# Scheduling edges around the normaliser reciprocal and the value weighting, a queue change for the first query stores, and a new unit order for the first output-gate projection block

A Trainium2 kernel in Tile, reviewed for correctness before it was run.

## The reference

~~~python
import math
import jax
import jax.numpy as jnp
from jax import lax
import numpy as np
D_MODEL = 1024
BATCH = 1
SEQ = 4096
DEPTH = 1
MIX_WIDTH = D_MODEL
A_WIDTH = MIX_WIDTH // 2
A_HEADS = 4
A_HEAD_DIM = A_WIDTH // A_HEADS
CHUNK = 128
CONV_K = 5
B_WIDTH = MIX_WIDTH - A_WIDTH
B_HEAD_DIM = 64
B_Q_HEADS = B_WIDTH // B_HEAD_DIM
B_KV_HEADS = 2
Q_PER_KV = B_Q_HEADS // B_KV_HEADS
WINDOW = 128
BLOCK = 128
N_BUCKETS = 32
MAX_DISTANCE = 128
EPS = 1e-6
NEG_INF = -1e30
IN_COLS = (2 * A_WIDTH + A_WIDTH + A_WIDTH + A_WIDTH + 4 * A_HEADS
           + B_WIDTH + 2 * B_KV_HEADS * B_HEAD_DIM + B_WIDTH)
kernel_name = 'hybrid_mlstm_swa_parallel_heads'
def rms_norm(x, w):
    xf = x.astype(jnp.float32)
    y = xf * lax.rsqrt(jnp.mean(xf * xf, axis=-1, keepdims=True) + EPS)
    return (y * w.astype(jnp.float32)).astype(x.dtype)
def centred_depthwise_conv(u, w, b):
    ch = u.shape[-1]
    out = lax.conv_general_dilated(
        u, w[:, None, :].astype(u.dtype), window_strides=(1,),
        padding=[(CONV_K // 2, CONV_K // 2)],
        dimension_numbers=('NWC', 'WIO', 'NWC'), feature_group_count=ch)
    return out + b.astype(u.dtype)
def mlstm_one_direction(q, k, v, i_pre, f_pre):
    bsz, seqlen, nh, dh = q.shape
    nc = seqlen // CHUNK
    def chunks(t):
        return t.reshape(bsz, nc, CHUNK, nh, -1).transpose(1, 0, 3, 2, 4)
    def gchunks(t):
        return t.reshape(bsz, nc, CHUNK, nh).transpose(1, 0, 3, 2)
    qc, kc, vc = chunks(q), chunks(k) * (dh ** -0.5), chunks(v)
    lic = gchunks(i_pre)
    lfc = gchunks(jax.nn.log_sigmoid(f_pre))
    tril = jnp.tril(jnp.ones((CHUNK, CHUNK), dtype=bool))
    def step(carry, inp):
        C, n, m = carry
        qt, kt, vt, li, lf = inp
        b = jnp.cumsum(lf, axis=-1)
        dmat = jnp.where(tril, b[..., :, None] - b[..., None, :] + li[..., None, :], -jnp.inf)
        inter = m[..., None] + b
        m_t = jnp.maximum(inter, jnp.max(dmat, axis=-1))
        s = jnp.einsum('bhtd,bhsd->bhts', qt, kt) * jnp.exp(dmat - m_t[..., None])
        inter_w = jnp.exp(inter - m_t)
        num = (jnp.einsum('bhts,bhsd->bhtd', s, vt)
               + inter_w[..., None] * jnp.einsum('bhtk,bhkv->bhtv', qt, C))
        den = jnp.sum(s, axis=-1) + inter_w * jnp.einsum('bhtk,bhk->bht', qt, n)
        h = num / jnp.maximum(jnp.abs(den), jnp.exp(-m_t))[..., None]
        b_last = b[..., -1]
        w_log = b_last[..., None] - b + li
        m_new = jnp.maximum(m + b_last, jnp.max(w_log, axis=-1))
        decay = jnp.exp(m + b_last - m_new)
        w = jnp.exp(w_log - m_new[..., None])
        C = decay[..., None, None] * C + jnp.einsum('bhs,bhsk,bhsv->bhkv', w, kt, vt)
        n = decay[..., None] * n + jnp.einsum('bhs,bhsk->bhk', w, kt)
        return (C, n, m_new), h
    init = (jnp.zeros((bsz, nh, dh, dh), jnp.float32),
            jnp.zeros((bsz, nh, dh), jnp.float32),
            jnp.zeros((bsz, nh), jnp.float32))
    _, hs = lax.scan(step, init, (qc, kc, vc, lic, lfc))
    return hs.transpose(1, 0, 3, 2, 4).reshape(bsz, seqlen, nh, dh)
def t5_bucket(rel):
    nb = N_BUCKETS // 2
    max_exact = nb // 2
    ret = jnp.where(rel > 0, nb, 0)
    n = jnp.abs(rel)
    nf = jnp.maximum(n, 1).astype(jnp.float32)
    large = max_exact + (jnp.log(nf / max_exact) / math.log(MAX_DISTANCE / max_exact)
                         * (nb - max_exact)).astype(jnp.int32)
    large = jnp.minimum(large, nb - 1)
    return ret + jnp.where(n < max_exact, n, large)
def windowed_gqa(q, k, v, sink, rel_bias):
    bsz, seqlen = q.shape[:2]
    nb = seqlen // BLOCK
    qb = q.reshape(bsz, nb, BLOCK, B_KV_HEADS, Q_PER_KV, B_HEAD_DIM)
    def band(t):
        tb = t.reshape(bsz, nb, BLOCK, B_KV_HEADS, B_HEAD_DIM)
        tp = jnp.pad(tb, ((0, 0), (1, 1), (0, 0), (0, 0), (0, 0)))
        return jnp.concatenate([tp[:, :-2], tp[:, 1:-1], tp[:, 2:]], axis=2)
    kw, vw = band(k), band(v)
    scores = jnp.einsum('bnqhgd,bnkhd->bnhgqk', qb, kw) * (B_HEAD_DIM ** -0.5)
    q_off = jnp.arange(BLOCK)
    k_off = jnp.arange(3 * BLOCK) - BLOCK
    rel = k_off[None, :] - q_off[:, None]
    bias = rel_bias.astype(jnp.float32)[t5_bucket(rel)]
    bias = bias.transpose(2, 0, 1).reshape(B_KV_HEADS, Q_PER_KV, BLOCK, 3 * BLOCK)
    key_pos = jnp.arange(nb)[:, None] * BLOCK + k_off[None, :]
    key_ok = (key_pos >= 0) & (key_pos < seqlen)
    mask = (jnp.abs(rel) <= WINDOW)[None, :, :] & key_ok[:, None, :]
    scores = jnp.where(mask[None, :, None, None], scores + bias, NEG_INF)
    sink_l = sink.astype(jnp.float32).reshape(B_KV_HEADS, Q_PER_KV)[:, :, None]
    m = jnp.maximum(jnp.max(scores, axis=-1), sink_l)
    p = jnp.exp(scores - m[..., None])
    denom = jnp.sum(p, axis=-1) + jnp.exp(sink_l - m)
    out = jnp.einsum('bnhgqk,bnkhd->bnqhgd', p, vw) / denom.transpose(0, 1, 4, 2, 3)[..., None]
    return out.reshape(bsz, seqlen, B_Q_HEADS * B_HEAD_DIM)
def hybrid_layer(x, norm_w, w_in, conv_w, conv_b, gate_b, mhn_w, sink, rel_bias, w_out):
    bsz, seqlen, _ = x.shape
    hn = rms_norm(x, norm_w)
    proj = hn @ w_in.astype(hn.dtype)
    sizes = [2 * A_WIDTH, A_WIDTH, A_WIDTH, A_WIDTH, 4 * A_HEADS,
             B_WIDTH, B_KV_HEADS * B_HEAD_DIM, B_KV_HEADS * B_HEAD_DIM, B_WIDTH]
    cuts = [int(c) for c in np.cumsum(sizes)[:-1]]
    qk_a, v_a, o_a, z_a, g_a, q_b, k_b, v_b, z_b = jnp.split(proj, cuts, axis=-1)
    qk_a = jax.nn.silu(centred_depthwise_conv(qk_a, conv_w, conv_b))
    q_a, k_a = jnp.split(qk_a.astype(jnp.float32), 2, axis=-1)
    hs = (bsz, seqlen, A_HEADS, A_HEAD_DIM)
    q_a, k_a = q_a.reshape(hs), k_a.reshape(hs)
    v_a = v_a.astype(jnp.float32).reshape(hs)
    gates = g_a.astype(jnp.float32) + gate_b.astype(jnp.float32)
    i_f, i_b, f_f, f_b = jnp.split(gates, 4, axis=-1)
    h_fwd = mlstm_one_direction(q_a, k_a, v_a, i_f, f_f)
    h_bwd = jnp.flip(mlstm_one_direction(jnp.flip(q_a, 1), jnp.flip(k_a, 1), jnp.flip(v_a, 1),
                                         jnp.flip(i_b, 1), jnp.flip(f_b, 1)), 1)
    h = jax.nn.sigmoid(o_a.astype(jnp.float32)).reshape(hs) * (h_fwd + h_bwd)
    h = h * lax.rsqrt(jnp.mean(h * h, axis=-1, keepdims=True) + EPS)
    h = h * mhn_w.astype(jnp.float32).reshape(A_HEADS, A_HEAD_DIM)
    y_a = h.reshape(bsz, seqlen, A_WIDTH) * jax.nn.silu(z_a.astype(jnp.float32))
    qh = q_b.astype(jnp.float32).reshape(bsz, seqlen, B_Q_HEADS, B_HEAD_DIM)
    kh = k_b.astype(jnp.float32).reshape(bsz, seqlen, B_KV_HEADS, B_HEAD_DIM)
    vh = v_b.astype(jnp.float32).reshape(bsz, seqlen, B_KV_HEADS, B_HEAD_DIM)
    y_b = windowed_gqa(qh, kh, vh, sink, rel_bias) * jax.nn.silu(z_b.astype(jnp.float32))
    y = jnp.concatenate([y_a, y_b], axis=-1).astype(x.dtype)
    return x + y @ w_out.astype(x.dtype)
def setup_inputs(seed: int = 0) -> dict:
    key = jax.random.key(seed)
    ks = jax.random.split(key, 12)
    f32 = jnp.float32
    x = jax.random.normal(ks[0], (BATCH, SEQ, D_MODEL), f32)
    norm_w = 1.0 + 0.02 * jax.random.normal(ks[1], (DEPTH, D_MODEL), f32)
    w_in = jax.random.normal(ks[2], (DEPTH, D_MODEL, IN_COLS), f32) * (D_MODEL ** -0.5)
    conv_w = jax.random.normal(ks[3], (DEPTH, CONV_K, 2 * A_WIDTH), f32) * (CONV_K ** -0.5)
    conv_b = 0.02 * jax.random.normal(ks[4], (DEPTH, 2 * A_WIDTH), f32)
    ig_b = 0.1 * jax.random.normal(ks[5], (DEPTH, 2 * A_HEADS), f32)
    fg_b = (jnp.tile(jnp.linspace(3.0, 6.0, A_HEADS, dtype=f32), 2)[None, :]
            + 0.1 * jax.random.normal(ks[6], (DEPTH, 2 * A_HEADS), f32))
    gate_b = jnp.concatenate([ig_b, fg_b], axis=-1)
    mhn_w = 1.0 + 0.02 * jax.random.normal(ks[7], (DEPTH, A_WIDTH), f32)
    sink = 0.5 * jax.random.normal(ks[8], (DEPTH, B_Q_HEADS), f32)
    rel_bias = 0.5 * jax.random.normal(ks[9], (N_BUCKETS, B_Q_HEADS), f32)
    w_out = jax.random.normal(ks[10], (DEPTH, MIX_WIDTH, D_MODEL), f32) * (MIX_WIDTH ** -0.5)
    final_norm_w = 1.0 + 0.02 * jax.random.normal(ks[11], (D_MODEL,), f32)
    return {'x': x, 'norm_w': norm_w, 'w_in': w_in, 'conv_w': conv_w, 'conv_b': conv_b,
            'gate_b': gate_b, 'mhn_w': mhn_w, 'sink': sink, 'rel_bias': rel_bias,
            'w_out': w_out, 'final_norm_w': final_norm_w}
def reference(x, norm_w, w_in, conv_w, conv_b, gate_b, mhn_w, sink, rel_bias, w_out, final_norm_w):
    for layer in range(DEPTH):
        x = hybrid_layer(x, norm_w[layer], w_in[layer], conv_w[layer], conv_b[layer],
                         gate_b[layer], mhn_w[layer], sink[layer], rel_bias, w_out[layer])
    return rms_norm(x, final_norm_w)
_drawn_inputs = setup_inputs
def setup_inputs(seed=0):
    import zlib
    import numpy as np
    out = dict(_drawn_inputs(seed))
    spreads = {}
    factors = {'norm_w': 3.337,
     'conv_b': 46.183,
     'mhn_w': 23.536,
     'sink': 64.0,
     'rel_bias': 3.081,
     'final_norm_w': 8.004}
    for name, (base, spread) in spreads.items():
        noise = np.random.default_rng([zlib.crc32(name.encode()), seed]).standard_normal(out[name].shape)
        drawn = base * np.exp(spread * noise) if base else spread * noise
        out[name] = jnp.asarray(drawn.astype(out[name].dtype))
    for name, factor in factors.items():
        out[name] = (out[name] * factor).astype(out[name].dtype)
    return out
~~~

## The kernel before

This version passed the check below.

Parts that the change does not touch are left out, as marked.

~~~python
import math
from contextlib import ExitStack
import numpy as np
import concourse.bass as bass
import concourse.tile as tile
from concourse import mybir
from concourse.masks import make_identity
F32 = mybir.dt.float32
F32R = mybir.dt.float32r
BF16 = mybir.dt.bfloat16
AF = mybir.ActivationFunctionType
ALU = mybir.AluOpType
PSUM = bass.MemoryType.PSUM
DRAM = bass.MemoryType.DRAM
S = 4096
D = 1024
KT = 8
NH = 4
NCH = 32
EPS = 1e-6
BIG = 1e30
EV = 400
BUCKET_STARTS = [0, 1, 2, 3, 4, 5, 6, 7, 8, 12, 16, 23, 32, 46, 64, 91]
# ... lines 24 to 27 left out
def setup(nc, tc, A, es):
    c = Ctx()
    c.nc, c.tc, c.A, c.es = nc, tc, A, es
    c.cp = es.enter_context(tc.tile_pool(name="const", bufs=1))
    c.wp = es.enter_context(tc.tile_pool(name="wgt", bufs=12))
    c.xp = es.enter_context(tc.tile_pool(name="xbuf", bufs=14))
    dp = es.enter_context(tc.tile_pool(name="dram", bufs=1, space=DRAM))
    pp = []
    nb = {"pj": 3, "a": 2, "b": 2, "c": 1}
    c.ps = lambda tag, shape, name: pp[-1].tile(shape, F32, tag=tag, bufs=c.nb[tag], name=name)
    c.nb = nb
    c.psum_es = None
    def psum(nb):
# ... lines 41 to 44 left out
        pp.append(c.psum_es.enter_context(tc.tile_pool(name=f"psum{len(pp)}", bufs=1, space=PSUM, reuse_waits="tile")))
    c.psum = psum
    psum(nb)
    c.xT_d = dp.tile([KT // 2, 128, 4, S], F32, name="xT_d")
    c.at_d = dp.tile([NCH, 128, 512], F32, name="at_d")
    c.bv_d = dp.tile([8, 32, 512], F32, name="bv_d")
    c.m_d = dp.tile([2, NCH, NH, 128], F32, name="m_d")
    c.w_d = dp.tile([2, NCH, NH, 128], F32, name="w_d")
    c.q_d = dp.tile([NCH, 128, 512], F32, name="q_d")
    c.k_d = dp.tile([NCH, 128, 512], F32, name="k_d")
    c.kf_d = dp.tile([NCH, 128, 516], F32, name="kf_d")
    c.v_d = dp.tile([NCH, 128, 516], F32, name="v_d")
    c.cb_d = dp.tile([NCH, 128, 516], F32, name="cb_d")
    c.rs_d = dp.tile([16, 256], F32, name="rs_d")
    c.r_d = dp.tile([NCH, 2, 4, 128], F32, name="r_d")
    c.bt_d = dp.tile([4, 128, 2, 512], F32, name="bt_d")
    c.y_d = dp.tile([NCH, 128, KT, 128], F32, name="y_d")
    c.xo_d = dp.tile([NCH // 2, 2, 128, 4, 256], F32, name="xo_d")
    c.x0_d = dp.tile([2, 2, 128, 4, 256], F32, name="x0_d")
    c.wt_d = dp.tile([7, 2, 128, 2, 2, 512], F32, name="wt_d")
    c.ident = c.cp.tile([128, 128], F32, name="ident")
    make_identity(nc, c.ident)
    c.nw = c.cp.tile([128, KT], F32, name="nw")
    c.nhalf = c.cp.tile([128, 4], F32, name="nhalf")
    nc.gpsimd.memset(c.nhalf, -0.5)
    c.gbias = c.wp.tile([128, 512 + 4 * 320], F32, tag="w8", name="G")
    G = c.gbias[:, 0:512].rearrange("p (a b h n) -> p a b h n", a=2, b=2, h=NH)
    c.GI, c.GF = G[:, 0], G[:, 1]
    c.R = c.cp.tile([128, NCH, 2, 4], F32, name="R")
    return c
def xtile(c, shape, dt, name):
    return c.xp.tile(shape, dt, tag="x4", name=name)
def wtile(c, shape, name):
    return c.wp.tile(shape, F32R, tag="w8", name=name)
# ... lines 79 to 117 left out
def three_k(nc, out, ops, first, last):
    wh, wl, xh, xl = ops
    nc.tensor.matmul(out, wl, xh, start=first, stop=False)
    nc.tensor.matmul(out, wh, xl, start=False, stop=False)
    nc.tensor.matmul(out, wh, xh, start=False, stop=last)
def three(nc, out, pairs):
    for i, ops in enumerate(pairs):
        three_k(nc, out, ops, i == 0, i == len(pairs) - 1)
def pass1(c):
    nc, tc, A = c.nc, c.tc, c.A
    NB = 16
    with ExitStack() as es:
        wk = es.enter_context(tc.tile_pool(name="p1", bufs=1, reuse_waits="tile"))
# ... lines 131 to 136 left out
        SS, KEPT = {}, {}
# ... lines 138 to 142 left out
        def norm_now(b):
            for i in range(2):
                x = x_in[2 * b + i]
                ss = wk.tile([128, 2], F32, tag="ss", bufs=2, name=f"ss{b}_{i}")
                jk = wk.tile([128, D], BF16, tag="xf", bufs=2, name=f"jk{b}_{i}")
                nc.scalar.activation(jk, x, AF.Square, accum_out=ss[:, 0:1])
                rstd = wk.tile([128, 1], F32, name=f"rstd{b}_{i}")
# ... lines 150 to 153 left out
        def norm_both(b):
            norm_sq(b)
            ss, xs = SS.pop(b)
            with tc.high_priority(offset=EV):
                rstd = wk.tile([128, 2], F32, name=f"rstd{b}")
# ... lines 159 to 165 left out
        def norm_sq(b):
            ss = wk.tile([128, 2], F32, tag="ss", bufs=2, name=f"ss{b}")
            xs = [x_in[2 * b], x_in[2 * b + 1]]
            for i in range(2):
                jk = wk.tile([128, D], BF16, tag="xf", bufs=2, name=f"jk{b}_{i}")
                nc.scalar.activation(jk, xs[i], AF.Square, accum_out=ss[:, i:i + 1])
            SS[b] = ss, xs
        def norm_scale(b):
            ss, xs = SS.pop(b)
            rstd = wk.tile([128, 2], F32, name=f"rstd{b}")
# ... lines 176 to 180 left out
        RAW, RSB = {}, {}
        def load_rows(b):
            if b >= NB:
                return
            t = c.wp.tile([128, 2, D], F32, tag="w8", name=f"xr{b}")
# ... lines 186 to 195 left out
        def norm_rows(b, after=None):
# ... lines 197 to 201 left out
            rstd = wk.tile([128, 2], F32, tag="rstd", bufs=2, name=f"rstd{b}")
# ... lines 203 to 206 left out
        def spread(b):
            if b >= NB:
                return
            RSB[b] = wk.tile([128, 256], F32, tag="rsb", bufs=2, name=f"rsb{b}")
# ... lines 211 to 238 left out
        ohb = c.wp.tile([128, 1168], F32, tag="w8", name="ohb")
# ... lines 240 to 263 left out
        def small_loads():
            r = {}
            r["gb"] = wk.tile([128, 2, 2, 4], F32, name="gb")
            nc.sync.dma_start(r["gb"], A["gate_b"].partition_broadcast(128).rearrange("p (a b d) -> p a b d", a=2, b=2))
            sink = r["sink"] = wk.tile([128, 2, 2, 2], F32, name="sink")
# ... lines 269 to 271 left out
            r["nsink"] = wk.tile([128, 2, 2, 2], F32, name="nsink")
# ... lines 273 to 289 left out
        SB = [[wk.tile([128, 384], F32, name=f"s{h}_{i}") for i in range(6)] for h in range(2)]
# ... lines 291 to 294 left out
        c.NG = wk.tile([128, 2, NCH, 4], F32, name="NG")
        KK, Q, V, XT, ST = {}, {}, {}, {}, {}
        def att_a(sl, g):
# ... lines 298 to 307 left out
            if g == 0:
                st = wk.tile([128, 4], F32, tag="st", bufs=4, name=f"st{sl}")
# ... lines 310 to 336 left out
        PT, AB, OP = {}, {}, {}
# ... lines 338 to 348 left out
        def att_o(sl, i):
# ... lines 350 to 361 left out
            if kv == 0:
                AB[n] = wk.tile([128, 4, 128], F32, tag="ab", bufs=1, name=f"ab{n}")
# ... lines 364 to 373 left out
        def slot(sl):
            T = lambda i: (lambda: att_t(sl, i))
            O = lambda i: (lambda: att_o(sl - 1, i))
# ... lines 377 to 401 left out
        def kproj(b):
            R = {}
# ... lines 404 to 428 left out
        def vproj(b):
            R = {}
            def unit(i, k):
# ... lines 432 to 437 left out
                w = wkv[k][:, :, 128:272]
                nc.tensor.matmul(vp, xh[k][:, cs], w, start=(k == 0), stop=False)
                nc.tensor.matmul(vp[:, 0, :], xl[k][:, cs], w[:, 0, :], start=False, stop=(k == KT - 1))
                if k < KT - 1:
                    return
                vg = wk.tile([128, 144], F32, tag="vg", bufs=2, name=f"vg{n}")
# ... lines 444 to 446 left out
                vt = wk.tile([128, 2, 128], F32R, tag="v", bufs=7, name=f"v{n}")
# ... lines 448 to 458 left out
        def qproj(b):
            R = {}
            Q[b] = []
            def unit(m, k, j):
# ... lines 463 to 472 left out
                qt = wk.tile([128, 4, 2, 64], F32R, tag="q", bufs=6, name=f"q{b}_{m}")
# ... lines 474 to 486 left out
        def w2_stage(i):
# ... lines 488 to 490 left out
            W2S[i] = wk.tile([128, 512], F32, tag="xf", bufs=2, name=f"w2s{j}{k}")
# ... lines 492 to 527 left out
        norm_now(0)
        for i, (ks, u) in enumerate(zip(((0, 1, 2), (3,), (4, 5), (6, 7)), transposes(0))):
            with behind(c, LAST.get("cast")):
                for k in ks:
# ... lines 532 to 543 left out
        with behind(c, LAST["wq"]):
            pow1 = norm_both(1)
        with behind(c, pow1):
            run(vproj(0))
        load_x(2)
        bias_gather()
        with behind(c, LAST["scaled"]):
            nc.vector.tensor_scalar(nsink, sink, -1.0, None, ALU.mult)
        interleave(qproj(0), [lambda: None] * 2 + transposes(1))
        with behind(c, LAST["q"]):
            norm(2)
        with behind(c, LAST["gather"]):
            load_rows(3)
        norm_rows(3, LAST["q"])
        interleave(kproj(1) + vproj(1) + transposes(2), [(lambda g=g, s=s: att_a(s, g)) for s in range(2) for g in range(4)])
        c.w2 = []
        with behind(c, LAST["gather"]):
            for h in range(2):
                load_raw(3, h)
        spread(3)
        rsb3 = LAST["rsb"]
        for b in range(NB - 3):
            if b:
                spread(b + 3)
            with behind(c, rsb3 if b == 1 else None):
                load_rows(b + 4)
            s1 = slot(4 * b + 1)
            A1 = slot(4 * b) + [lambda: norm_rows(b + 4, LAST["act"])]
            A1 += s1[:5] + [lambda: scale_raw(b + 3)] + s1[5:]
            A2 = slot(4 * b + 2) + slot(4 * b + 3)
            interleave(qproj(b + 1), A1)
            f2, tu = kproj(b + 2) + vproj(b + 2), splits(b + 3)
            for p, u in zip((6,12,18,24,25)[::-1], tu[::-1]):
                f2.insert(p, u)
            interleave(f2, A2)
        w2_stage(0)
        c.x7 = XT
        pieces = []
        for sl in range(4 * (NB - 3), 4 * NB):
            pieces += slot(sl)
        pieces += [(lambda i=i: att_o(2 * NCH - 1, i)) for i in range(3)]
        hooks = [(2 + 6 * i, lambda i=i: w2_piece(i)) for i in range(16)]
        hooks += [(p, lambda i=i: gate1(c, wk, i)) for i, p in enumerate((52, 54, 55, 57, 58, 60, 64))]
        hooks.append((94, keep_first))
        hooks.sort(key=lambda h: h[0])
        hooks += [(100, lambda: gate2(c, wk)), (113, lambda: gate3(c, wk))]
        for p, f in hooks[::-1]:
            pieces.insert(p, f)
        fill = qproj(NB - 2) + kproj(NB - 1) + vproj(NB - 1) + qproj(NB - 1) + v2_units(range(31, 27, -1))
        interleave(fill, pieces)
        sinks()
def block_sums(eng, r):
    (a, d), (b, e) = [(x[:, :, 0:128], x[:, :, 128:256]) for x in r]
    eng.tensor_tensor(out=a, in0=a, in1=d, op=ALU.subtract)
    eng.tensor_tensor(out=d, in0=d, in1=e, op=ALU.add)
    eng.tensor_tensor(out=e, in0=e, in1=a, op=ALU.subtract)
    return eng.tensor_tensor(out=b, in0=b, in1=e, op=ALU.subtract)
def w2_split(c, w, st, k):
    s = c.nw[:, k:k + 1]
    c.nc.scalar.activation(w[:, k % 2, 0, :], st, AF.Copy, scale=s)
    c.nc.vector.scalar_tensor_tensor(w[:, k % 2, 1, :], st, s, f32(w[:, k % 2, 0, :]), ALU.mult, ALU.subtract)
def xview7(c, n, k):
    t = c.x7[n // 2][k // 2]
    cs = slice(2 + (n % 2) * 128, 130 + (n % 2) * 128)
    return t[:, k % 2, 0, cs], t[:, k % 2, 1, cs]
def gate1(c, wk, i):
    nc = c.nc
    f = c.GF.rearrange("p a h n -> p (a h n)")
    if i == 0:
        cw = c.cp.tile([128, 8, 5], F32, name="cw")
        cb = c.cp.tile([128, 8], F32, name="cb")
        for t, nm in ((cw, "conv_w"), (cb, "conv_b")):
            nc.sync.dma_start(t, c.A[nm])
            nc.gpsimd.tensor_scalar(t, t, 0.5, None, ALU.mult)
        c.cwb = cw, cb
        c.g1 = xtile(c, [128, 4, 256], F32, "g0")
    e, z, z2, p = [c.g1[:, i, :] for i in range(4)]
    if i == 0:
        nc.vector.scalar_tensor_tensor(e, f, -1.0, f, ALU.mult, ALU.max)
        nc.scalar.activation(e, e, AF.Exp, scale=-1.0)
        nc.vector.tensor_scalar(z, e, 2.0, None, ALU.add)
        return
    if i < 5:
        nc.vector.reciprocal(z[:, 64 * i - 64:64 * i], z[:, 64 * i - 64:64 * i])
        return
    if i == 5:
# ... lines 630 to 640 left out
    tri = c.tri = wk.tile([128, 2, 128], F32, tag="vg", bufs=2, name="tri")
# ... lines 642 to 648 left out
def gate2(c, wk):
# ... lines 650 to 659 left out
    cm = c0
    for out, src in ((cm[:, 0], a[:, 0]), (backwards(cm[:, 1]), backwards(a[:, 1]))):
        nc.vector.tensor_tensor_scan(out, src, src, -3.0e38, ALU.max, ALU.max)
    cl = c.cp.tile([128, 16], F32, name="cl")
    for i, src in enumerate((b[:, 0, 127:128], b[:, 1, 0:1], cm[:, 0, 127:128], cm[:, 1, 0:1])):
        nc.vector.tensor_copy(cl[:, i:i + 1], src)
    c.g = cl, cm, a, b
def gate3(c, wk):
    nc = c.nc
    cl, cm, a, b = c.g
    rp = c.ps("b", [1, 4, 128], "rp")
    for i in range(4):
        nc.tensor.transpose(rp[:, i, :], cl[:, i:i + 1], c.ident)
    rows = xtile(c, [1, 7, NH, NCH], F32, "rows")
    one = rows[:, 6].rearrange("p h n -> p (h n)")
    nc.vector.tensor_copy(rows[:, 0:4].rearrange("p a h n -> p (a h n)"), rp)
    ml = xtile(c, [1, 3, 2, NH, NCH], F32, "ml")
    nc.gpsimd.memset(ml[:, 1, :, :, 0:1], 0.0)
    nc.gpsimd.memset(rows[:, 4:6, :, 0:1], -3.0e38)
    nc.vector.tensor_copy(rows[:, 4:6, :, 1:], rows[:, 0:2, :, :NCH - 1])
    nc.vector.tensor_scalar(rows[:, 2:4, :, 0:1], rows[:, 2:4, :, 0:1], 0.0, None, ALU.max)
    nc.vector.tensor_tensor_scan(ml[:, 0].rearrange("p d h n -> p (d h n)"),
                                 rows[:, 4:6].rearrange("p d h n -> p (d h n)"),
                                 rows[:, 2:4].rearrange("p d h n -> p (d h n)"), 0.0, ALU.add, ALU.max)
    nc.vector.tensor_add(ml[:, 1, :, :, 1:], ml[:, 0, :, :, :NCH - 1], rows[:, 0:2, :, :NCH - 1])
    dec = ml[:, 2]
    nc.vector.tensor_sub(dec, ml[:, 1], ml[:, 0])
    nc.scalar.activation(dec, dec, AF.Exp)
    nc.gpsimd.memset(one, 1.0)
    c.g = cl, cm, a, b, ml, dec, one
def rnorm(c):
    nc = c.nc
    nc.vector.reciprocal(c.R, c.R)
    tp = c.ps("b", [128, 2, 128], "rtp")
    for i in range(2):
        nc.tensor.transpose(tp[:, i, :], c.R[:, 16 * i:16 * i + 16].rearrange("p n a g -> p (n a g)"), c.ident)
    rt = xtile(c, [128, 2, 128], F32, "rt")
    nc.scalar.copy(rt, tp)
    for i in range(2):
        nc.sync.dma_start(c.r_d[16 * i:16 * i + 16].rearrange("n a g q -> (n a g) q"), rt[:, i, :])
def gate4(c):
    nc = c.nc
    cl, cm, a, b, ml, dec, one = c.g
    mp = c.ps("b", [128, 4], "mp")
    for i in range(4):
        nc.tensor.matmul(mp[:, i:i + 1], ml[:, 1 - i // 2, i % 2].rearrange("p h n -> p (h n)"), one[:, 0:1],
                         start=True, stop=True)
    dp = c.ps("b", [128, 256], "dp")
    nc.tensor.matmul(dp, one, dec.rearrange("p a h n -> p (a h n)"), start=True, stop=True)
    c.decay = c.cp.tile([128, 2, NH, NCH], F32, name="decay")
    nc.vector.tensor_copy(c.decay.rearrange("p a h n -> p (a h n)"), dp)
    nc.vector.tensor_copy(cl[:, 4:8], mp)
    nc.vector.tensor_scalar(cl[:, 8:10], cl[:, 6:8], -1.0, None, ALU.mult)
    nc.gpsimd.memset(cl[:, 10:11], 0.5 * math.log(128.0))
    gm = xtile(c, [128, 4, 2, 128], F32, "gm")
    M, gt = gm[:, 3], gm
    for d in range(2):
        nc.vector.tensor_scalar(M[:, d, :], cm[:, d, :], cl[:, 4 + d:5 + d], None, ALU.max)
        for h in range(NH):
            nc.sync.dma_start(c.m_d[d, :, h, :], M[h * NCH:h * NCH + NCH, d, :])
        nc.scalar.activation(gt[:, 0, d, :], a[:, d, :], AF.Exp, bias=cl[:, 8 + d:9 + d])
        nc.scalar.activation(gt[:, 1, d, :], M[:, d, :], AF.Exp, bias=cl[:, 4 + d:5 + d], scale=-1.0)
        for h in range(NH):
            nc.sync.dma_start(c.w_d[d, :, h, :], gt[h * NCH:h * NCH + NCH, 1, d, :])
    nc.vector.tensor_add(gt[:, 2], b, M)
    nc.scalar.activation(gt[:, 2], gt[:, 2], AF.Exp, bias=cl[:, 10:11], scale=-1.0)
    c.g = a, gt
def gate5(c):
    nc = c.nc
    a, gt = c.g
    c.TM = c.cp.tile([128, 3, 2, 128], F32, name="TM")
# ... lines 731 to 755 left out
def pass2(c):
    nc, tc, A = c.nc, c.tc, c.A
    with ExitStack() as es:
# ... lines 759 to 774 left out
        CB, HL, XB = {NCH - 1: C0}, {}, {}
        c.late = {}
        VS, KTS, WV, KF, US = dict(c.v2), {}, {}, {}, {}
# ... lines 778 to 783 left out
        def sunit(i):
            T = {}
# ... lines 786 to 795 left out
        def wunit(z):
            t, g = divmod(z, 4)
            T = {}
# ... lines 799 to 820 left out
        def punit(b):
            T = {}
# ... lines 823 to 835 left out
        UNITS = [lambda z=z: wunit(z) for z in range(16)]
# ... lines 837 to 839 left out
        SIDE = {}
        def side(b):
# ... lines 842 to 847 left out
            for z, u in enumerate(SIDE[b][1]):
                for d, f in zip((0, 3, 4, 5), u):
                    if ((0, 0, 4, 6) if b > 3 else (0, 0, 3))[z] + d == t:
                        with behind(c, c.kfs):
# ... lines 852 to 870 left out
        def qkproj(b, m):
# ... lines 872 to 875 left out
            R = {}
            def unit(lo, hi, k, j):
                if lo == 0 and k == 0 and j == 0:
                    R["U"] = c.slot([128, 516], F32, f"U{b}_{m}")
                if k == 0 and j == 0:
                    R["p"] = c.ps("pj", [128, 512], f"up{b}_{m}_{lo}")
                up, U = R["p"], R["U"]
                xh, xl = xv(b, k, lo, hi)
                a, x = ((1, xh), (0, xl), (0, xh))[j]
                nc.tensor.matmul(up[:, 0:hi - lo], w[k // 2][:, k % 2, a, cs], x, start=(k == 0 and j == 0),
                                 stop=(k == KT - 1 and j == 2))
                if k < KT - 1 or j < 2:
                    return
                nc.scalar.copy(U[:, lo:hi], up[:, 0:hi - lo])
                if hi != parts[-1][1]:
                    return
                if m == 4 and b:
                    HL[b] = wk.tile([128, 8, 4], F32, tag="hl", bufs=2, name=f"hl{b}")
                if b == 7:
                    nc.gpsimd.memset(U[:, 514:516], 0.0)
                else:
                    nc.gpsimd.tensor_copy(U[:, 512:516], HL[b + 1][:, m, :])
                if b:
                    nc.gpsimd.tensor_copy(HL[b][:, m, :], U[:, 0:4])
                cm = (h + 4) if m >= 4 else h
                acc = c.slot([128, 512], F32, f"qk{b}_{m}")
                c.ucopy = nc.scalar.activation(acc, U[:, 0:512], AF.Identity, bias=cb[:, cm:cm + 1], scale=cw[:, cm, 0:1])
                for t in range(1, 5):
                    nc.vector.scalar_tensor_tensor(acc, U[:, t:t + 512], cw[:, cm, t:t + 1], acc, ALU.mult, ALU.add)
                def finish():
                    th = c.slot([128, 512], F32, f"th{b}_{m}")
                    c.qth = nc.scalar.activation(th, acc, AF.Tanh)
                    nc.vector.scalar_tensor_tensor(acc, th, 1.0, acc, ALU.add, ALU.mult)
                    dst = c.k_d if m >= 4 else c.q_d
                    nc.sync.dma_start(dst[4 * b:4 * b + 4, :, h * 128:h * 128 + 128].rearrange("n p t -> p n t"),
                                      acc.rearrange("p (n t) -> p n t", n=4))
                    if m >= 4:
                        KTS[b, h] = acc
                if m > 3 or m in (0, 3) and b:
                    c.late[m] = finish
                else:
                    finish()
            return [[[(lambda z=z: unit(*z)) for z in [(lo, hi, k, j) for j in range(3)]] for k in range(KT)]
                    for lo, hi in parts]
        def flat(parts):
            return [u for p in parts for k in p for u in k]
        def last_two(b):
            p2, p3 = qkproj(b, 2), qkproj(b, 3)
            out = flat(p2[:-1]) + flat(p3[:-1])
            for k in range(KT):
                out += p2[-1][k] + p3[-1][k]
                out.append(cost(0.0, lambda k=k: XB.setdefault(b - 1, []).append(load_xt(c, b - 1, 2, "xb", k))))
            return out
        def last_three():
            ps = [qkproj(7, m) for m in (1, 2, 3)]
            xb = lambda k: cost(0.0, lambda: XB.setdefault(6, []).append(load_xt(c, 6, 2, "xb", k)))
            out = [u for p in ps for u in flat(p[:-1])]
            out += [xb(k) for k in range(4)]
            for k in range(KT):
                out += [u for p in ps for u in p[-1][k]]
                if k % 2:
                    out.append(xb(4 + k // 2))
            return out
        def ktp(b, h):
            acc = KTS[b, h]
            tp = c.ps("b", [128, 4, 128], f"ktp{b}_{h}")
            for i in range(4):
# ... lines 943 to 946 left out
            KTS[b, h] = kt
        def weigh(n):
            wh = xtile(c, [128, NH, 2, 129], F32R, f"wvh{n}")
            wl = xtile(c, [128, NH, 2, 129], F32R, f"wvl{n}")
# ... lines 951 to 959 left out
        def kvmm(n, hh):
            b, i = n // 4, n % 4
            C = CB[n]
# ... lines 963 to 985 left out
        for b in range(7, -1, -1):
# ... lines 987 to 994 left out
                    c.late[3]()
            if b == 0:
                assert not UNITS
                def weights(i):
                    for j in range(2):
                        opweights(c, i, j)
                weights(0)
                weights(1)
                for i in range(4):
                    c.whole(0, i)
                    for u in flat(qkproj(0, i)):
                        u()
                weights(2)
                weights(3)
            for m in range(4, 8):
                us = flat(qkproj(b, m))
                for i, u in enumerate(us):
                    u()
                    if i % 12 == 11:
                        side(b)
                if m > 4:
                    c.late[m - 1]()
                if b == 7 and m in (5, 6):
                    w2q((0, 1) if m == 5 else (2, 3))
                if b == 7 and m == 6:
                    gate4(c)
                    rnorm(c)
            n3 = 4 * b + 3
            if b < 7:
                weigh(n3)
            def kvp(n, hh):
                if hh == 0 and n > n3 - 3:
                    weigh(n - 1)
                kvmm(n, hh)
            at = [((8, 16, 28, 38)[h] / 96, lambda h=h, b=b: ktp(b, h)) for h in range(NH)]
            at.append((17 / 96, lambda: c.late[7]()))
            if b:
                at.append((39 / 96, lambda: c.late[0]()))
            k0 = 44 if b == 7 else 34
            at += [((k0 + (96 - k0) * (4 * (n3 - n) + hh) / 16) / 96, lambda n=n, hh=hh: kvp(n, hh))
                   for n in range(n3, n3 - 4, -1) for hh in range(NH)]
            if b == 0:
                weights(4)
                c.whole(0, 4)
                weights(5)
                fill = take(c, 72)
                at = [(min(96 * p / 72, 1) if p < 0.4 else (38 + 34 * (p * 96 - 34) / 62) / 72, f) for p, f in at]
                at.append((0.6, lambda: load_scan(c, 0, ("k", "q"))))
                at.append((0.8, lambda: load_scan(c, 0, ("e", "w"))))
            else:
                fill = flat(qkproj(b, 0))
                if b == 7:
                    fill.append(cost(0.0, lambda: (gate5(c), weigh(n3))))
                fill += last_three() if b == 7 else flat(qkproj(b, 1)) + last_two(b)
            place(fill, at)
def opweights(c, i, j, pool=None):
    nc = c.nc
    if pool is None:
        w = wtile(c, [128, 2, 2, 512], f"wt{i}_{j}")
        nc.sync.dma_start(f32(w), c.wt_d[WORD[i], j])
        c.wt[i] += [[w[:, k, a, :] for a in range(2)] for k in range(2)]
        return
    for k in range(2):
        r = []
        for a in range(2):
# ... lines 1060 to 1063 left out
WORD = (0, 1, 2, 3, 5, 4, 6)
OPT = ((0, 0), (3, 1), (2, 1), (2, 0), (3, 0), (1, 0), (1, 1))
# ... lines 1066 to 1100 left out
def gate_stream(c):
    nc = c.nc
    OPS, RAW = {}, {}
# ... lines 1104 to 1120 left out
    def pair(j):
        def small(tag, bufs, name):
            return c.slot([128, NH, 128], F32, name)
        P = {}
# ... lines 1125 to 1174 left out
                    f(m, t)
        out = []
        for i in range(7):
            us = [(lambda z=(i, k, a): mm(*z)) for k in range(4) for a in range(3)]
            us.insert(4, cost(0.0, lambda i=i: ahead(i)))
            out += us
        return out
    first, second = pair(0), pair(1)
    a, b = len(first) - 13, 39
    out = first[:a] + second[:b] + first[a:] + second[b:]
    for j in range(2, NCH // 2):
        out += pair(j)
    c.stream, c.whole = out, whole
def take(c, n):
    out = []
    while n and c.stream:
        u = c.stream.pop(0)
        n -= getattr(u, "cost", 1.0) > 0
        out.append(u)
    return out
def zunits(c, tiles, b, pairs=True):
    nc = c.nc
    wb = c.w3
    xT = c.XZ
    R, nxt = {}, []
    def unit(pr, k, i):
        if k == 0:
            R[i] = c.ps("pj", [128, 512], f"zbp{b}_{2 * pr + i}")
        ps = R[i]
        g = 2 * pr + i
        w = wb[k // 2][:, k % 2, :, g * 128:g * 128 + 128]
        three_k(nc, ps, (w[:, 0, :], w[:, 1, :], xT[k][:, 0, :], xT[k][:, 1, :]), k == 0, k == KT - 1)
        if pr and i and b < 7:
            nxt.append(load_xt(c, b + 1, 0, "xc", k))
            c.XZ = nxt
        if k < KT - 1:
            return
        t, at = tiles(f"{b}_{g}")
        nc.sync.dma_start(at, c.at_d[4 * b:4 * b + 4, :, g * 128:g * 128 + 128].rearrange("n p t -> p n t"))
        tv = t.rearrange("p n t -> p (n t)")
        nc.scalar.activation(tv, ps, AF.Tanh, scale=0.5)
        nc.vector.scalar_tensor_tensor(tv, tv, 1.0, ps, ALU.add, ALU.mult)
        nc.vector.tensor_mul(tv, tv, at.rearrange("p n t -> p (n t)"))
        nc.gpsimd.dma_start(c.y_d[4 * b:4 * b + 4, :, 4 + g, :].rearrange("n p t -> p n t"), t)
    if pairs:
        seq = [(pr, k, i) for pr in range(2) for k in range(KT) for i in range(2)]
    else:
        seq = [(pr, k, i) for pr in range(2) for i in range(2) for k in range(KT)]
    return [(lambda z=z: unit(*z)) for z in seq]
def pass3(c):
    nc, tc, A = c.nc, c.tc, c.A
    with ExitStack() as es:
        wk = c.p23
        c.psum({"pj": 3, "n": 2, "c": 1})
        Ls, OZ, TZ, HS, NUM, FIN = c.Ls, c.OZ, c.TZ, {}, {}, {}
        def small(tag, bufs, name):
            return c.slot([128, NH, 128], F32, name)
        c.small = small
        def load(n, names):
            load_scan(c, n, names)
        def zweights(j):
            w = wtile(c, [128, 2, 2, 512], f"w3_{j}")
            load_split(c, w[:, :, 0, :], w[:, :, 1, :], win_src(c, 2 * j, 2, 2560, 512), 2 * j, 2, 512, f"w3s{j}")
            c.w3.append(w)
        def decays(n):
# ... lines 1240 to 1250 left out
        def scores(n):
            L = Ls[n]
# ... lines 1253 to 1258 left out
        def state(n):
            CN, CC = Ls[n + 1]["cc"], Ls[n]["cc"]
# ... lines 1261 to 1268 left out
        def heads(n, h):
            L, C = Ls[n], Ls[n]["cc"]
# ... lines 1271 to 1274 left out
            for d in range(2):
                out = num[:, i, d * 129:d * 129 + 129]
                nc.tensor.matmul(out, L["w"][:, d, h, :], C[:, h, d, :], start=True, stop=False)
                nc.tensor.matmul(out, L["e"][:, d, h, :], L["v"][:, h, :], start=False, stop=True)
            if i == 0:
                return
# ... lines 1281 to 1284 left out
            r = wk.tile([128, 2, 2], F32, tag="r", bufs=2, name=f"r{n}_{g}")
            den = num[:, :, 0:258].rearrange("p h (a d) -> p h a d", a=2)[:, :, :, 128]
            nc.vector.scalar_tensor_tensor(r, den, -1.0, tmpair(c, 2, n, g), ALU.mult, ALU.max)
            nc.vector.tensor_max(r, r, den)
            nc.vector.reciprocal(r, r)
            for z in range(2):
                u = hs[:, 2 * g + z, :]
                nc.scalar.activation(u, num[:, z, 0:128], AF.Copy, scale=r[:, z, 0:1])
                nc.vector.scalar_tensor_tensor(u, num[:, z, 129:257], r[:, z, 1:2], u, ALU.mult, ALU.add)
            if g == 0:
                return
            to, zs = OZ["o", n], OZ["z", n]
            nc.vector.scalar_tensor_tensor(hs, to, 1.0, hs, ALU.add, ALU.mult)
            ss = wk.tile([128, NH], F32, tag="ss", bufs=2, name=f"ss3_{n}")
            jk = wk.tile([128, 128], BF16, tag="jk", bufs=1, name=f"jk3_{n}")
# ... lines 1300 to 1303 left out
            def last():
                for h in range(NH):
                    nc.vector.scalar_tensor_tensor(hs[:, h, :], hs[:, h, :], ss[:, h:h + 1], zs[:, h, :],
                                                   ALU.mult, ALU.mult)
            FIN[n] = last
# ... lines 1309 to 1315 left out
            nc.gpsimd.dma_start(c.y_d[n][:, 0:4, :], ya)
        wk.tile([128, 128], BF16, tag="jk", bufs=1, name="jk3")
        decays(0)
        for u in take(c, 4):
            u()
        with behind(c, c.rawd):
            load(1, ("e", "w", "k", "q"))
        scores(0)
        for j in range(2):
            opweights(c, 6, j, True)
        with behind(c, c.em):
            weigh_q(0)
            weigh_q(1)
        for u in take(c, 8):
            u()
        def ztiles(nm):
            return [small("oz", 6, f"{g}z{nm}") for g in "ab"]
        zs = []
        for n in range(NCH):
            m = n + 1
            if n:
                load(m, ("w", "cc"))
            if m < NCH:
                with behind(c, c.em):
                    state(n)
            with behind(c, c.rawd if n == 0 else None):
                load(n + 2, ("e",))
                if n == 0:
                    load(2, ("q",))
            fill = take(c, 42)
            if n == NCH - 2:
                c.XZ = xz = []
                zs = zunits(c, ztiles, 0)
                fill += [cost(0.0, lambda k=k: xz.append(load_xt(c, 0, 0, "xc", k))) for k in range(KT)] + zs[:12]
                zs = zs[12:]
            if m == NCH:
                fill = zs
            pieces = [lambda: decays(m), lambda: None]
            pieces += [(lambda h=h: heads(n, h)) for h in range(NH)]
            pieces.insert(4, lambda: load(m, ("v",)) if n else None)
            pieces.append(lambda: (load(n + 2, ("kf",)), weigh_q(m) if m > 1 else None))
            if n:
                pieces.append(lambda: yout(n - 1))
            if m < NCH:
                def ends():
                    with behind(c, c.em):
                        FIN.pop(n)()
                pieces.append(lambda: (scores(m), load(n + 2, ("k",)), load(n + 3, ("q",))))
                pieces.append(ends)
            else:
                pieces += [lambda: FIN.pop(n)()] + [lambda: None] * 5 + [lambda: yout(n)] + [lambda: None] * 2
            if n == NCH - 3:
                for at, i in ((1, 0), (5, 1), (8, 2)):
                    pieces.insert(at, lambda i=i: zweights(i))
            if n == NCH - 2:
                pieces.insert(1, lambda: zweights(3))
            interleave(fill, pieces)
def out_prep(c, wk, t):
    nc, A = c.nc, c.A
    st = [xtile(c, [128, D], F32, f"wos{t}_{i}") for i in range(2)]
    for i in range(2):
        r = (t + 4 * i) * 128
        nc.sync.dma_start(st[i], A["w_out"][r:r + 128, :])
        nc.scalar.activation(st[i], st[i], AF.Copy, scale=c.ws[:, t:t + 1] if i == 0 else 0.5)
    b11, b12, b21, b22 = st[0][:, 0:512], st[0][:, 512:], st[1][:, 0:512], st[1][:, 512:]
    tt = [wk.tile([128, 2, 512], F32, tag="t", bufs=2, name=f"wot{t}_{i}") for i in range(2)]
# ... lines 1382 to 1395 left out
def out_split(c, wk, i, t, src):
    nc = c.nc
    if t % 2 == 0:
        if i == 0:
            w = wk.tile([128, 2, 2, 512], F32R, tag="wx", bufs=2, name=f"wo{i}_{t}")
# ... lines 1401 to 1406 left out
class OutPair:
# ... lines 1408 to 1427 left out
    def rows(self):
        c, wk, j = self.c, self.wk, self.j
        self.u = wk.tile([128, 512], F32, tag="u", bufs=1, name=f"u{j}")
        for n in (2 * j, 2 * j + 1):
            if self.xl:
                c.XR[n] = xtile(c, [128, D], F32, f"xr{n}")
            else:
                c.XR[n] = wk.tile([128, D], F32, tag="x", bufs=4, name=f"xr{n}")
# ... lines 1436 to 1440 left out
    def prep(self, i):
# ... lines 1442 to 1444 left out
        if i in (1, 4):
            self.s = wk.tile([128, 2, 4, 128], F32, tag="t", bufs=2, name=f"s{j}_{i}")
# ... lines 1447 to 1524 left out
def tail(c):
    nc, tc, A = c.nc, c.tc, c.A
    c.psum({"pj": 8})
    with ExitStack() as es:
        wk = es.enter_context(tc.tile_pool(name="p4", bufs=1, reuse_waits="tile"))
        c.w4 = [[] for _ in range(7)]
        c.act = None
        c.ws = wk.tile([128, 4], F32, name="ws")
        nc.sync.dma_start(c.ws, A["mhn"])
        nc.gpsimd.tensor_scalar(c.ws, c.ws, 0.5, None, ALU.mult)
        def ztiles(nm):
            t = wk.tile([128, 2, 4, 128], F32, tag="x", bufs=4, name="zb" + nm)
            return t[:, 0], t[:, 1]
        fnw = wk.tile([128, D], F32, name="fnw")
        nc.sync.dma_start(fnw, A["fnw"].partition_broadcast(128))
        for b in range(1, 8):
            u = zunits(c, ztiles, b)
            for f in u[:10]:
                f()
# ... lines 1544 to 1554 left out
        def square(n):
            x = c.XR.pop(n)
            ss = wk.tile([128, 1], F32, tag="ss", bufs=2, name=f"ss4_{n}")
            jk = wk.tile([128, D], BF16, tag="jk", bufs=1, name=f"jk4_{n}")
# ... lines 1559 to 1575 left out
        LAST = {}
        def finish_last(n, i):
            x = c.XR[n]
            if i == 0:
                LAST["ss"] = wk.tile([128, 6], F32, name="ss_last")
            ss = LAST["ss"]
            jk = wk.tile([128, D], BF16, tag="jk", bufs=1, name=f"jk_last{i}")
# ... lines 1583 to 1626 left out
def body(nc, tc, A):
    with ExitStack() as es:
# ... lines 1629 to 1633 left out
        with tc.manual_schedule(engines={mybir.EngineType.PE}):
            pass1(c)
            with ExitStack() as es2:
                c.p23 = es2.enter_context(tc.tile_pool(name="p23", bufs=1, reuse_waits="tile"))
                c.slot = lambda shape, dt, name: c.p23.tile(shape, dt, tag="s", bufs=20, name=name)
                c.carry = lambda name: c.p23.tile([128, NH, 129], F32, tag="kc", bufs=4, name=name)
# ... lines 1640 to 1669 left out
def kernel(**inputs):
    import concourse.bacc as bacc
    from concourse.bass_utils import run_bass_kernel_spmd
    nc = bacc.Bacc("TRN2", target_bir_lowering=False, num_devices=1)
    arrays, A = {}, {}
    for name, a in host(**inputs).items():
        arrays[name] = a
        A[name] = nc.dram_tensor(name, a.shape, mybir.dt.from_np(a.dtype), kind="ExternalInput").ap()
    A["out"] = nc.dram_tensor("out", (S, D), F32, kind="ExternalOutput").ap()
# ... lines 1679 to 1683 left out
~~~

## The change

The edit tunes overlap without changing the arithmetic. The reciprocal in `rnorm` and the last block's `weigh` calls are queued behind work that matters more on their engines, and the first query stores leave the sync queue for the gpsimd queue. Block 0 of the z projection now finishes one PSUM group before it starts the next, so its epilogues spread over the end of pass 3. The prefetch of block 1's x tiles moves to the third group, so that the loads are issued earlier.

~~~diff
--- before.py
+++ after.py
@@ -572,9 +572,9 @@
             A1 += s1[:5] + [lambda: scale_raw(b + 3)] + s1[5:]
             A2 = slot(4 * b + 2) + slot(4 * b + 3)
             interleave(qproj(b + 1), A1)
             f2, tu = kproj(b + 2) + vproj(b + 2), splits(b + 3)
-            for p, u in zip((6,12,18,24,25)[::-1], tu[::-1]):
+            for p, u in zip((6, 12, 18, 24, 25)[::-1], tu[::-1]):
                 f2.insert(p, u)
             interleave(f2, A2)
         w2_stage(0)
         c.x7 = XT
@@ -590,8 +590,9 @@
         for p, f in hooks[::-1]:
             pieces.insert(p, f)
         fill = qproj(NB - 2) + kproj(NB - 1) + vproj(NB - 1) + qproj(NB - 1) + v2_units(range(31, 27, -1))
         interleave(fill, pieces)
+        c.abv = LAST["abv"]
         sinks()
 def block_sums(eng, r):
     (a, d), (b, e) = [(x[:, :, 0:128], x[:, :, 128:256]) for x in r]
     eng.tensor_tensor(out=a, in0=a, in1=d, op=ALU.subtract)
@@ -688,9 +689,10 @@
     nc.gpsimd.memset(one, 1.0)
     c.g = cl, cm, a, b, ml, dec, one
 def rnorm(c):
     nc = c.nc
-    nc.vector.reciprocal(c.R, c.R)
+    with behind(c, c.abv):
+        nc.vector.reciprocal(c.R, c.R)
     tp = c.ps("b", [128, 2, 128], "rtp")
     for i in range(2):
         nc.tensor.transpose(tp[:, i, :], c.R[:, 16 * i:16 * i + 16].rearrange("p n a g -> p (n a g)"), c.ident)
     rt = xtile(c, [128, 2, 128], F32, "rt")
@@ -906,9 +908,10 @@
                     th = c.slot([128, 512], F32, f"th{b}_{m}")
                     c.qth = nc.scalar.activation(th, acc, AF.Tanh)
                     nc.vector.scalar_tensor_tensor(acc, th, 1.0, acc, ALU.add, ALU.mult)
                     dst = c.k_d if m >= 4 else c.q_d
-                    nc.sync.dma_start(dst[4 * b:4 * b + 4, :, h * 128:h * 128 + 128].rearrange("n p t -> p n t"),
+                    q = nc.gpsimd if b == 7 and m < 4 else nc.sync
+                    q.dma_start(dst[4 * b:4 * b + 4, :, h * 128:h * 128 + 128].rearrange("n p t -> p n t"),
                                       acc.rearrange("p (n t) -> p n t", n=4))
                     if m >= 4:
                         KTS[b, h] = acc
                 if m > 3 or m in (0, 3) and b:
@@ -1023,9 +1026,10 @@
             if b < 7:
                 weigh(n3)
             def kvp(n, hh):
                 if hh == 0 and n > n3 - 3:
-                    weigh(n - 1)
+                    with behind(c, None if b else c.kta), behind(c, None if b else c.ktv):
+                        weigh(n - 1)
                 kvmm(n, hh)
             at = [((8, 16, 28, 38)[h] / 96, lambda h=h, b=b: ktp(b, h)) for h in range(NH)]
             at.append((17 / 96, lambda: c.late[7]()))
             if b:
@@ -1203,9 +1207,9 @@
         ps = R[i]
         g = 2 * pr + i
         w = wb[k // 2][:, k % 2, :, g * 128:g * 128 + 128]
         three_k(nc, ps, (w[:, 0, :], w[:, 1, :], xT[k][:, 0, :], xT[k][:, 1, :]), k == 0, k == KT - 1)
-        if pr and i and b < 7:
+        if pr and i == int(pairs) and b < 7:
             nxt.append(load_xt(c, b + 1, 0, "xc", k))
             c.XZ = nxt
         if k < KT - 1:
             return
@@ -1344,9 +1348,9 @@
                     load(2, ("q",))
             fill = take(c, 42)
             if n == NCH - 2:
                 c.XZ = xz = []
-                zs = zunits(c, ztiles, 0)
+                zs = zunits(c, ztiles, 0, False)
                 fill += [cost(0.0, lambda k=k: xz.append(load_xt(c, 0, 0, "xc", k))) for k in range(KT)] + zs[:12]
                 zs = zs[12:]
             if m == NCH:
                 fill = zs
~~~

## The check

The check is the build for the chip, then a run in the instruction-level simulator with its race detector on. The run must end, and the outputs must be finite and agree with the reference within bounds. The ways it can end:

A. it passes
B. a data race: two accesses to the same memory (SBUF, PSUM or DRAM) that nothing orders, a PSUM bank conflict among them
C. a semaphore race: a wait that different increments can meet, or an increment or clear that is not ordered with a wait and can change what the wait sees
D. deadlock or hang: instructions wait on each other for ever, whether the build finds the cycle, the simulator stops, or the run times out
E. NaN or inf turns up in an output or on the way
F. wrong values: finite, but they differ from the reference by more than the check allows
G. a read of memory that was never written or still holds another tile's data, or an access out of bounds
H. the build refuses the kernel: no space, an operand or instruction that the hardware rules do not allow, or a check of the builder such as low-precision accumulation
I. the chip stops the program with an error

## The review, before the run

**Prefetch in `zunits`, the riskiest part.** With `pairs=False` the order is (pr, i, k). `i == int(pairs)` therefore fires at pr=1, i=0, eight units before the last read of `xT[k]` at pr=1, i=1. The new load gets a new tile, and the units hold `xT = c.XZ`, bound when `zunits` was called. Rebinding `c.XZ = nxt` does not redirect the i=1 reads. All eight k values append, so block 1 finds a full list. With `pairs=True` the condition is still i==1, so the tail is unchanged.

**Slots for those loads.** `xbuf` has 14 slots. If `load_xt` draws from it, eight old and eight new tiles do not fit together. The late loads then wait for the i=1 matmuls, which read only old x tiles and `w3`. That is a wait without a cycle.

**List indices at trace time.** The stream has 16 pairs of 7·12 = 84 costed units, 1344 in all. Pass 2 takes 72, the start of pass 3 takes 4 and 8, and 30 trips of 42 use the remaining 1260. At n=30 the fill is therefore eight zero-cost loads and `zs[:12]`. Those twelve are now g=0 with k=0..7 and g=1 with k=0..3, where before they stopped at k=5.

So `wb[3]` is first needed at unit 6 of 12. `zweights(3)` is piece 1 of 12 at n=30, so it runs before that unit. The eight `xz.append` entries precede every `zs` unit.

**PE order at n=30, the least trusted place.** Unit 6 now makes PE wait for `w3_3` at about the point of `heads(30, 2)`. If the staging of `w3_3` needed an `xbuf` slot freed only by later heads, the build would find a cycle.

My count, inferring that e and w are `xbuf` tiles because L["w"] and L["e"] are 4 KB each: e30, e31, w30, w31, eight xc tiles and one staging tile make 13 of 14. The stream's raw tiles are gone by then. It fits, but narrowly, and `load_split` and `load_scan` are not shown.

**`s` slots (20).** The g=0 epilogue now takes `at` and `t` during n=30. The loads for n+2 and n+3 have ended and the stream's operands are gone, so pressure is below steady state. Both tiles free themselves after the multiply and the store.

**PSUM.** Three `pj` banks now hold one growing group at a time instead of two. Each group opens with start at k=0 and closes at k=7. Each has its own 512-column bank, so the Trainium skill's PSUM page on one start clearing another group's bits raises no problem. A later `pj` tile reuses g=0's bank after the tanh and the `scalar_tensor_tensor`, and neither needs `at`.

**Query stores on gpsimd.** `q` is local to `finish`, and `b` and `m` come from the closure, also for the deferred m=0 and m=3. Both sides are F32. The same access shape already goes out on gpsimd for `y_d`. The readers of `q_d` and the reuse of `acc` get tracked dependencies whichever queue issues. The Trainium skill's DMA page says queues share the same engines and that order comes from completion semaphores, which the framework emits.

**Ordering edges.** `behind(c, None)` is already used (`rsb3 if b == 1 else None`). `c.kta` and `c.ktv` are evaluated only at b=0, after `ktp` has run for earlier blocks and for heads 0 to 2 of this one. Each edge points to an instruction traced earlier. PE keeps program order, so the transposes that feed those copies precede `kvmm`, and no cycle appears.

`c.abv` is set at the end of pass 1, before `sinks()` and long before `rnorm` at b=7, m=6. The edge adds to the data dependencies on `c.R` and removes none.

**Names.** `LAST["abv"]`, `c.kta` and `c.ktv` are not assigned in any shown line. The hunk offsets account for every changed line, so they must already be set in omitted code. A missing one would stop the build.

**Numerics.** The matmul order inside each group, the operands and the epilogue are identical, and no new memory is read.

Chances: A 80, B 4, C 1, D 7, E 1, F 2, G 1, H 4, I 0.

Forecast: A.

## The result

The version deadlocked.

~~~text
DeadlockException: Deadlock detected!
Tile w3s3_18731 (needed by I-18732, InstDMACopy from kernel.py::81) is waiting for a slot of tag 'x4' of pool 'xbuf' (bufs=14); all of that tag's slots are held by CC30_18511, CC31_18690, E30_18352, E31_18517, W30_18508, W31_18687, xc0_0_18696, xc0_1_18698, xc0_2_18700, xc0_3_18702, xc0_4_18704, xc0_5_18706, xc0_6_18708, xc0_7_18710.
If the tiles on a line above must be live at the same time, raise bufs= for their tag or give some of them another tag.
  line 1683, in kernel: with tile.TileContext(nc, schedule_with_timeline_sim=True) as tc:
~~~

## The repair

A later version passed the same check. Against the failing version:

~~~diff
--- before.py
+++ after.py
@@ -1202,19 +1202,19 @@
     xT = c.XZ
     R, nxt = {}, []
     def unit(pr, k, i):
         if k == 0:
             R[i] = c.ps("pj", [128, 512], f"zbp{b}_{2 * pr + i}")
         ps = R[i]
         g = 2 * pr + i
         w = wb[k // 2][:, k % 2, :, g * 128:g * 128 + 128]
         three_k(nc, ps, (w[:, 0, :], w[:, 1, :], xT[k][:, 0, :], xT[k][:, 1, :]), k == 0, k == KT - 1)
-        if pr and i == int(pairs) and b < 7:
+        if pr and i and b < 7:
             nxt.append(load_xt(c, b + 1, 0, "xc", k))
             c.XZ = nxt
         if k < KT - 1:
             return
         t, at = tiles(f"{b}_{g}")
         nc.sync.dma_start(at, c.at_d[4 * b:4 * b + 4, :, g * 128:g * 128 + 128].rearrange("n p t -> p n t"))
         tv = t.rearrange("p n t -> p (n t)")
         nc.scalar.activation(tv, ps, AF.Tanh, scale=0.5)
         nc.vector.scalar_tensor_tensor(tv, tv, 1.0, ps, ALU.add, ALU.mult)
@@ -1343,19 +1343,19 @@
                 with behind(c, c.em):
                     state(n)
             with behind(c, c.rawd if n == 0 else None):
                 load(n + 2, ("e",))
                 if n == 0:
                     load(2, ("q",))
             fill = take(c, 42)
             if n == NCH - 2:
                 c.XZ = xz = []
-                zs = zunits(c, ztiles, 0, False)
+                zs = zunits(c, ztiles, 0)
                 fill += [cost(0.0, lambda k=k: xz.append(load_xt(c, 0, 0, "xc", k))) for k in range(KT)] + zs[:12]
                 zs = zs[12:]
             if m == NCH:
                 fill = zs
             pieces = [lambda: decays(m), lambda: None]
             pieces += [(lambda h=h: heads(n, h)) for h in range(NH)]
             pieces.insert(4, lambda: load(m, ("v",)) if n else None)
             pieces.append(lambda: (load(n + 2, ("kf",)), weigh_q(m) if m > 1 else None))
             if n:
~~~

## Which parts matter

Each of these was run through the same check:

- only the part of the repair at lines 1211 to 1211 (from `if pr and i == int(pairs) and b < 7:`) of the failing version: deadlocked, as before
- only the part of the repair at lines 1352 to 1352 (from `zs = zunits(c, ztiles, 0, False)`) of the failing version: passed the check

## Why

The cause is the reordered block-0 projection, `zs = zunits(c, ztiles, 0, False)`, together with the unchanged slice `zs[:12]`. It brings the first use of the last weight tile forward, to a point where that tile's staging buffer cannot yet have a slot.

**Slots of `x4` at trip n = 30, in code order.**
- E30 comes from `load(n + 2, ("e",))` at n = 28.
- W30 and CC30 come from `load(m, ("w", "cc"))` at n = 29, and E31 from the `e` load of the same trip.
- W31 and CC31 come from `load(m, ("w", "cc"))` at n = 30.
- xc0_0 to xc0_7 come from the eight zero-cost loads at the head of `fill`.

That is 6 + 8 = 14, the whole of `bufs=14`, and it is the tool's list of holders. The tile numbers rise in the same order.

Next in the code is `pieces.insert(1, lambda: zweights(3))`, whose staging tile `w3s3` is the waiter and would be the fifteenth tile. All the holders come before it.

**Who can release a slot.** Every `xc0_k` is read by all four groups, so none is free before the last group. E31, W31 and CC31 are read by the heads of trip 31. E30, W30 and CC30 are released only after `heads(30, 3)`, which still reads `L["w"]`, `L["e"]` and `C` for h = 3. With the insertion, that call is entry 7, counting from 0, of twelve pieces.

**The cycle.** Under `pairs=False` the first twelve units are group 0 with k = 0..7 and group 1 with k = 0..3. Unit 6, counting from 0, has k = 6 and reads `wb[k // 2]`, which is `wb[3]`. Twelve units spread over twelve pieces put unit 6 near `heads(30, 2)`, ahead of `heads(30, 3)`.

PE keeps the written order (`tc.manual_schedule(engines={mybir.EngineType.PE})`). PE therefore waits at unit 6 for `w3_3`, `w3_3` waits for `w3s3`, `w3s3` waits for a slot, and the slot waits for `heads(30, 3)`, which stands behind unit 6 on PE.

**The repair.** With the default `pairs=True` the order is (pr, k, i), so units 0 to 11 stop at k = 5 and need only `wb[0]` to `wb[2]`. Unit 12 is the first to read `wb[3]`, and it is in the fill of trip 31, after all heads of trip 30. `w3s3` may still wait, but for work already ahead of its consumer on PE. This cures the cycle; it adds no slots and silences nothing.

The part runs decide. Restoring only the line at 1352 passed, while restoring only the line at 1211 deadlocked as before. The prefetch condition `if pr and i == int(pairs) and b < 7:` is thus not the cause, and it equals i == 1 once every call uses `pairs=True`. The other edits (`behind` edges, gpsimd stores) remain in the passing version, so they do not cause the deadlock by themselves.

**Not settled.** `interleave`, `load_scan` and `load_split` are left out, so the exact place of unit 6 is inferred from the counts and the message. Whether the earlier prefetch of block 1 would cause trouble of its own under `pairs=False` was not reached. Issuing `zweights(3)` in an earlier trip while keeping the new order is not run.

## On a chip

The build stops, so this version never reaches a chip. If the same PE order and slot waits were emitted, PE would wait for ever at the `wb[3]` matmul; this rests on the code and on the Trainium skill's page on debugging hangs, which lists an unsatisfiable set of semaphore waits as a cause of hangs.

## The review in hindsight

The review found the right place and stated the exact condition: "If the staging of `w3_3` needed an `xbuf` slot freed only by later heads, the build would find a cycle." It also saw that unit 6 is now the first to need `wb[3]`.

It closed the suspicion with a miscount: "e30, e31, w30, w31, eight xc tiles and one staging tile make 13 of 14." The two `cc` tiles were dropped without a reason.

The printed line `load(m, ("w", "cc"))` creates one in the same call as `w`, and `heads` takes `L, C = Ls[n], Ls[n]["cc"]` and reads `C[:, h, d, :]` next to `L["w"]`. `state` uses trips n and n + 1 at once. Its shape, four heads by two directions by about 129 columns, is that of `wvh`, which `weigh` takes through `xtile`. Counting CC30 and CC31 gives 15 against 14.

Which pool `load_scan` uses is left out, and the review said so. Even so, a margin of one slot with two live tiles of the right size uncounted did not support 7 for D.

## What to carry to other kernels

When matmul units are reordered on an engine that keeps program order, recompute at which unit each weight tile is first read, and whether a fixed slice such as `zs[:12]` still stops short of it. Then list every live tile of the tag that the weight's staging needs, taking every name in each load call and both trips that are in flight. Where the tag is full, check that the work that frees a slot does not stand behind the consumer on the in-order engine.
